# A change to a kernel

A Trainium2 kernel in raw Bass. Each change is traced through the code before it is run; then its result is given, and at the end why.

## The inputs

From the reference program:

~~~python
D_MODEL = 1024
BATCH = 1
SEQ = 512
DEPTH = 1
GRID_W = 64
HEAD_DIM = 64
NA_HEADS = 8
NA_WIN_H = 8
NA_WIN_W = 16
GQA_HEADS = 8
GQA_KV_HEADS = 2
Q_BLOCK = 128
ROPE_THETA = 10000.0
PEER_HEADS = 8
PEER_NKEYS = 128
PEER_EXPERTS = PEER_NKEYS * PEER_NKEYS
PEER_QDIM = 256
PEER_HALF = PEER_QDIM // 2
PEER_TOPK = 16
PEER_CHUNK = 128
EPS = 1e-6
NA_WIDTH = NA_HEADS * HEAD_DIM
GQA_Q_WIDTH = GQA_HEADS * HEAD_DIM
GQA_KV_WIDTH = GQA_KV_HEADS * HEAD_DIM
IN_SPLITS = (NA_WIDTH, NA_WIDTH, NA_WIDTH, GQA_Q_WIDTH, GQA_KV_WIDTH, GQA_KV_WIDTH, D_MODEL, D_MODEL)
IN_WIDTH = sum(IN_SPLITS)
IN_SPLIT_POINTS = tuple(int(p) for p in np.cumsum(IN_SPLITS)[:-1])
PLE_DIM = 256
D_MIX_SSD = D_MODEL
D_MIX_CONV = D_MODEL
D_MIX = D_MIX_SSD + D_MIX_CONV
SSD_HEAD_DIM = 64
SSD_HEADS = D_MIX_SSD // SSD_HEAD_DIM
SSD_GROUPS = 2
HEADS_PER_GROUP = SSD_HEADS // SSD_GROUPS
D_STATE = 64
SSD_CONV_W = 4
CHUNK = 128
SSD_CONV_DIM = D_MIX_SSD + 2 * SSD_GROUPS * D_STATE
SC_CONV_W = 3
def setup_inputs(seed=0):
    out = dict(first_inputs(seed))
    for name, value in second_inputs(seed + 1).items():
        if name != "x":
            out[name + "_2"] = value
    return out
def setup_inputs(seed=0):
    import zlib
    import numpy as np
    out = dict(_drawn_inputs(seed))
    spreads = {}
    factors = {'gqa_q_norm_g': 3.447, 'gqa_k_norm_g': 3.252, 'ssd_conv_b_2': 3.496, 'd_skip_2': 2.843}
    for name, (base, spread) in spreads.items():
        noise = np.random.default_rng([zlib.crc32(name.encode()), seed]).standard_normal(out[name].shape)
        drawn = base * np.exp(spread * noise) if base else spread * noise
        out[name] = jnp.asarray(drawn.astype(out[name].dtype))
    for name, factor in factors.items():
        out[name] = (out[name] * factor).astype(out[name].dtype)
    return out
~~~

## The kernel

This version passes the check below. Parts that the changes do not touch are left out, as marked.

~~~python
from contextlib import ExitStack
import numpy as np
import concourse.bass as bass
from concourse import mybir
F32 = mybir.dt.float32
F32R = mybir.dt.float32r
U32 = mybir.dt.uint32
ALU = mybir.AluOpType
ACT = mybir.ActivationFunctionType
AX = mybir.AxisListType.X
P = 128
SEQ = 512
TT = SEQ // P
D = 1024
KT = D // P
EPS = 1e-6
GRID_W = 64
DH = 64
HEADS = 8
WIN_H, WIN_W = 8, 16
ATT_W = HEADS * DH
KV_HEADS = 2
KEYS = 2 * P
KEY0 = (0, P // 2, P + P // 2, SEQ - KEYS)
ROPE_THETA = 10000.0
PK = 128
PH = 8
TOPK = 16
EXPERTS = PK * PK
SLOTS = PH * TOPK
GT = TT - 1
DT = TT - 1
DN = DT * P
RG = 5
PAIRS = 5 * TOPK
E_SCORE, E_SLICES, E_LAST = (8, 13, 13, 10), 4, 2
EARLY = sum(E_SCORE) + DT * E_SLICES + E_LAST
LATE = PK - EARLY
DOTS_LINK, DOTS_TAIL = 9, (0, 13, 13, 5)
DOTS_TABLE = DT * DOTS_LINK + sum(DOTS_TAIL)
DOTS_FIRST = 10
HALF = P // 2
PIECES = 8
TABLED = 16 * PIECES * DT
SH = 16
SP_ = 64
SG = 2
HG = SH // SG
NS = 64
CONV_W, SC_W = 4, 3
XBC_TILES = (D + 2 * SG * NS) // P
PLE = 256
NEG = -1.0e30
# ... lines 54 to 60 stand in the diff
B_MIX = B_PQ + 4
B_PLE = B_MIX + 4
B_GATE = B_PLE + 1
NB = B_GATE + 2
WIN = 2048
RAW = 4
ZC = 256
I_XBC = 0
I_DT = XBC_TILES // 2
I_Z = I_DT + 1
I_SC = I_Z + D // ZC
NI = I_SC + 2 * KT
C_G1, C_G2, C_GPRE = 0, KT, 2 * KT
C_CW = 3 * KT
C_CB = C_CW + XBC_TILES * CONV_W
C_SW = C_CB + XBC_TILES
NCOL = C_SW + KT * SC_W
T_ID, T_TRI, T_IOTA, T_COS = 0, P, 2 * P, 3 * P
T_SIN = T_COS + TT * DH
NTAB = T_SIN + TT * DH
R_GQK = 0
R_DTB = R_GQK + ATT_W + KV_HEADS * DH
# ... lines 83 to 85 left out
def bc(ap, n):
    return ap.unsqueeze(len(ap.shape)).broadcast_to(list(ap.shape) + [n])
def by_col(ap):
    return ap.rearrange("p (r c) -> p c r", c=GRID_W)
def col_rows(ap):
    return ap.rearrange("p (c r) -> p c r", r=SEQ // GRID_W)
def mid(ap, n):
    return ap.unsqueeze(1).broadcast_to([ap.shape[0], n, ap.shape[1]])
class Core:
    def __init__(self, nc, ctx, t):
        self.nc, self.t = nc, t
        sb = lambda name, shape, dt=F32: ctx.enter_context(nc.sbuf_tensor(name, shape, dt))
        self.X = sb("x_res", [P, TT, D])
        self.XT = sb("XT", [P, KT, SEQ])
        self.tab = sb("tab_sb", [P, NTAB])
        self.cols = sb("cols_sb", [P, NCOL])
        self.rows = sb("rows_sb", [P, NROW])
# ... lines 103 to 105 left out
        self.half = sb("half", [P, 48])
        self.bank = [ctx.enter_context(nc.psum_tensor(f"bank{i}", [P, 512], F32)) for i in range(8)]
        self.w_loaded = [ctx.enter_context(nc.semaphore(f"w_loaded{i}")) for i in range(RING)]
        self.ur = sb("ur", [P, 2, KT * P])
        self.ar = sb("ar", [P, 2, SEQ])
        self.squared, self.meaned, self.rooted, self.scaled, self.turned, self.out_a, self.out_d = signals(
            nc, ctx, "squared meaned rooted scaled turned out_a out_d")
        self.row_in = signals(nc, ctx, "row_in0 row_in1 row_in2 row_in3")
        self.const_in, self.step = signals(nc, ctx, "const_in step")
        self.steps = 0
        self.xhi, self.xlo, self.whi, self.wlo, self.stored = signals(nc, ctx, "x_hi x_lo w_hi w_lo o_stored")
        self.ident = self.tab[:, T_ID:T_ID + P]
        self.tri = self.tab[:, T_TRI:T_TRI + P]
        self.iota = self.tab[:, T_IOTA:T_IOTA + P]
    def ring(self, ctx, name):
        self.W = ctx.enter_context(self.nc.sbuf_tensor(name, [P, RING, WBLK], F32))
    def w(self, b, n, cols=P):
        return self.W[:, b % RING, 0:n].rearrange("p (k c) -> p k c", c=cols)
    def load_w(self, sp, b):
        sp.dma_start(self.W[:, b % RING, :], self.t["w_stream"][b]).then_inc(self.w_loaded[b % RING], 16)
    def link(self, dve, ins):
        self.steps += 1
        ins.then_inc(self.step, 1)
        dve.wait_ge(self.step, self.steps)
    def wait_w(self, pe, b):
        pe.wait_ge(self.w_loaded[b % RING], 16 * (b // RING + 1))
def signals(nc, ctx, names):
    return [ctx.enter_context(nc.semaphore(n)) for n in names.split()]
N_FIRST, N_EXPERTS, N_FINAL, N_PRE, N_POST = range(5)
def norm_sums(act, c, src, junk, made=None, at=0):
    for tt in range(TT):
        if made is not None:
            act.wait_ge(made, at + tt + 1)
        act.activation(junk[:, tt], src[:, tt], ACT.Square, accum_out=c.ss[:, tt:tt + 1]).then_inc(c.squared, 1)
def norm_rsqrt(pool, c, n):
    pool.wait_ge(c.squared, (n + 1) * TT)
# ... lines 142 to 149 stand in the diff
ROWS_X, ROWS_BIAS, ROWS_RAW = (0,) * RAW, (1, 1, 1, 1), (5, 5, 1, 1)
def transposes_pe(pe, c, src, n):
    pe.wait_ge(c.scaled, SCALED[n])
    for kt in range(KT):
        if kt >= 4:
            pe.wait_ge(c.out_d if kt % 2 else c.out_a, n * KT // 2 + kt // 2 - 1)
        for tt in range(TT):
            mm = pe.transpose(c.bank[kt % 4][:, tt * P:(tt + 1) * P], src[:, tt, kt * P:(kt + 1) * P], c.ident)
        mm.then_inc(c.turned, 1)
def transposed_pe(pe, c, n):
    pe.wait_ge(c.out_a, (n + 1) * KT // 2)
    pe.wait_ge(c.out_d, (n + 1) * KT // 2)
def gains_act(act, c, col, n):
    for kt in range(0, KT, 2):
        act.wait_ge(c.turned, n * KT + kt + 1)
        act.activation(c.XT[:, kt], c.bank[kt % 4][:], ACT.Copy, scale=1.0 if col is None else c.cols[:, col + kt:col + kt + 1]).then_inc(c.out_a, 1)
def gains_dve(dve, c, col, n):
    for kt in range(1, KT, 2):
        dve.wait_ge(c.turned, n * KT + kt + 1)
        gain = 1.0 if col is None else c.cols[:, col + kt:col + kt + 1]
        dve.tensor_scalar(c.XT[:, kt], c.bank[kt % 4][:], gain, None, ALU.mult).then_inc(c.out_d, 1)
# ... lines 171 to 190 stand in the diff
            elif g < 8:
                copy(QK[:, i, ATT_W:], src[:, 0:P], 1.0)
                copy(a.vb[:, i], src[:, P:2 * P], 1.0).then_inc(sem, 1)
# ... lines 194 to 267 stand in the diff
                halves = lambda x: x.rearrange("p (h s f w) -> p h s f w", s=2, f=2, w=DH // 4)
                sin = c.tab[:, T_SIN + tt * DH:T_SIN + (tt + 1) * DH].rearrange("p (s f w) -> p s f w", s=2, f=2)
# ... lines 270 to 277 stand in the diff
                    cut = slice(256 * n0, 256 * n0 + 256)
# ... lines 279 to 319 stand in the diff
    PR = 4
    with ExitStack() as ctx:
        Pr = ctx.enter_context(nc.sbuf_tensor("Pr", [P, PR, SEQ], F32))
        PT = ctx.enter_context(nc.sbuf_tensor("PT", [P, PR, TT, P], F32))
        bias = ctx.enter_context(nc.sbuf_tensor("bias_sb", [P, 2, TT * KEYS], F32))
        vp = ctx.enter_context(nc.sbuf_tensor("v_cols", [P, 2 * TT - 1, ATT_W], F32))
        mx = ctx.enter_context(nc.sbuf_tensor("mx", [P, UNITS], F32))
        nm = ctx.enter_context(nc.sbuf_tensor("nm", [P, UNITS], F32))
        rs = ctx.enter_context(nc.sbuf_tensor("rs", [P, UNITS], F32))
        ri = ctx.enter_context(nc.sbuf_tensor("ri", [P, UNITS], F32))
        scored, maxed, negated, expd, turned, pt_a, pt_d, weighed, inverted, y_out, v_placed = signals(
            nc, ctx, "scored maxed negated expd turned2 pt_a pt_d weighed inverted y_out v_place")
        block = ctx.enter_context(nc.Block())
        psS, psT, psY = c.bank[0:3], c.bank[3:6], c.bank[6:8]
        @block.sync
        def _(sp):
            rows = t["va"].rearrange("(r c) d -> c r d", c=GRID_W)
            for at in range(2 * TT - 1):
                sp.dma_start(vp[:, at], rows[at * 8:at * 8 + 16]).then_inc(v_placed, 16)
            for h in range(HEADS):
                if h >= 2:
                    sp.wait_ge(negated, TT * (HEADS + h - 1))
                sp.dma_start(bias[:, h % 2], t["bias"][h]).then_inc(c.row_in[h % 2], 16)
        def head(at):
            return (at + HEADS) % (2 * HEADS)
        def width(u):
            return SEQ if u < HEADS * TT else KEYS
# ... lines 347 to 349 left out
        def _(pe):
            for i in range(UNITS + 3):
                if i < UNITS:
# ... lines 353 to 356 left out
                    if h < HEADS:
                        qT, kT = a.qz[:, h], a.kT[:, h // 2, KEY0[q]:KEY0[q] + KEYS]
                    else:
                        qT, kT = a.qzb[:, h - HEADS], a.kTb[:]
                    pe.matmul(psS[i % 3][:, 0:width(i)], qT[:, q * P:(q + 1) * P], kT, start=True, stop=True).then_inc(scored, 1)
                u = i - 2
                if 0 <= u < UNITS:
# ... lines 364 to 366 left out
                    for kt in range(width(u) // P):
                        mm = pe.transpose(psT[u % 3][:, kt * P:(kt + 1) * P], Pr[:, u % PR, kt * P:(kt + 1) * P], c.ident)
                    mm.then_inc(turned, 1)
                u = i - 3
                if 0 <= u < UNITS:
# ... lines 372 to 378 left out
                    last = width(u) // P - 1
# ... lines 380 to 387 left out
        def _(dve):
            for i in range(UNITS + 4):
                u = i - 3
                if 0 <= u < UNITS and u % 2:
                    dve.wait_ge(turned, u + 1)
                    if u >= PR:
                        dve.wait_ge(weighed, u - PR + 1)
                    dve.tensor_copy(PT[:, u % PR].rearrange("p a b -> p (a b)")[:, 0:width(u)], psT[u % 3][:, 0:width(u)]).then_inc(pt_d, 1)
                if i < UNITS:
# ... lines 397 to 399 left out
                    if h < HEADS:
                        if q == 0:
                            dve.wait_ge(c.row_in[h % 2], 16 * (ROWS_BIAS[h % 2] + h // 2 + 1))
                        dve.wait_ge(turned, i - PR + 1)
                        dve.tensor_tensor_reduce(Pr[:, i % PR, 0:KEYS], psS[i % 3][:, 0:KEYS], bias[:, h % 2, q * KEYS:(q + 1) * KEYS], 1.0, LOWEST,
                                                 ALU.add, ALU.max, mx[:, i:i + 1]).then_inc(maxed, 1)
                        dve.wait_ge(maxed, i + 1 - HEADS * TT)
                        dve.tensor_scalar(nm[:, i:i + 1], mx[:, i:i + 1], -1.0, None, ALU.mult).then_inc(negated, 1)
                    else:
                        dve.tensor_reduce(nm[:, i:i + 1], psS[i % 3][:], AX, ALU.max, negate=True).then_inc(negated, 1)
                u = i - 4
                if u >= 0 and u % TT == TT - 1:
                    at = u // TT
                    h, cut = head(at), slice(TT * at, TT * (at + 1))
                    dve.wait_ge(expd, TT * (at + 1))
                    dve.reciprocal(ri[:, cut], rs[:, cut]).then_inc(inverted, 1)
                    dve.wait_ge(inverted, at + 1)
                    dve.wait_ge(weighed, TT * (at + 1))
                    dve.tensor_tensor(a.y[:, :, h * DH:(h + 1) * DH], psY[at % 2][:, 0:TT * DH].rearrange("p (t w) -> p t w", w=DH),
                                      bc(ri[:, cut], DH), ALU.mult).then_inc(y_out, 1)
        @block.scalar
        def _(act):
            for i in range(UNITS + 3):
                u = i - 3
                if 0 <= u < UNITS and u % 2 == 0:
                    act.wait_ge(turned, u + 1)
                    if u >= PR:
                        act.wait_ge(weighed, u - PR + 1)
                    act.activation(PT[:, u % PR].rearrange("p a b -> p (a b)")[:, 0:width(u)], psT[u % 3][:, 0:width(u)], ACT.Copy).then_inc(pt_a, 1)
                if i < UNITS:
                    act.wait_ge(negated, i + 1)
                    if PR <= i < HEADS * TT:
                        act.wait_ge(turned, i - PR + 1)
                    src = psS[i % 3][:] if i < HEADS * TT else Pr[:, i % PR, 0:KEYS]
                    act.activation(Pr[:, i % PR, 0:width(i)], src, ACT.Exp, bias=nm[:, i:i + 1], accum_out=rs[:, i:i + 1]).then_inc(expd, 1)
def phase_merge(c, a, gat):
    nc = c.nc
    with ExitStack() as ctx:
        sb = lambda name, shape, dt=F32: ctx.enter_context(nc.sbuf_tensor(name, shape, dt))
        yT, mT = sb("yT", [P, KT, SEQ]), sb("mT", [P, KT, SEQ])
        sg = c.ur[:].rearrange("p r (j t) -> p r j t", j=2)
        Xh, Xl = sb("X1h", [P, KT, SEQ], F32R), sb("X1l", [P, KT, SEQ], F32R)
        PIECE = KT * P
        Wh = [sb(f"Ph{i}", [P, PIECE], F32R) for i in range(2)]
        Wl = [sb(f"Pl{i}", [P, PIECE], F32R) for i in range(2)]
        (grp, gated, halfd, merged, xg, added) = signals(
            nc, ctx, "m_grp gated halved merged x_grp x_added")
        block = ctx.enter_context(nc.Block())
        GP = 2 * KT
        OP = 4
# ... lines 450 to 452 left out
        def piece(i):
            b, part = (B_MERGE + i // 2, i % 2) if i < GP else (B_OUT + (i - GP) // OP, (i - GP) % OP)
            return b, c.W[:, b % RING, part * PIECE:(part + 1) * PIECE]
        def hi(act, i):
            b, src = piece(i)
            c.wait_w(act, b)
            if 2 <= i < GP + 2:
                act.wait_ge(grp, 4 * ((i - 2) // 2) + i % 2 + 1)
            elif i >= GP + 2:
                nh, part = divmod(i - 2 - GP, OP)
                act.wait_ge(xg, nh * OG + (OG if part == OP - 1 else part + 1))
            act.activation(Wh[i % 2][:], src, ACT.Copy).then_inc(c.whi, 1)
        def lo(dve, i):
            dve.wait_ge(c.whi, W_MERGE + i + 1)
            dve.tensor_tensor(Wl[i % 2][:], piece(i)[1], Wh[i % 2][:].bitcast(F32), ALU.subtract).then_inc(c.wlo, 1)
        @block.sync
        def _(sp):
            sp.dma_start(gat.x[:], c.t["norm2"]).then_inc(c.const_in, 16)
            for b in range(5, B_PQ):
                if b < B_OUT:
                    sp.wait_ge(grp, 4 * (b - B_MERGE + 1))
# ... lines 474 to 477 left out
        def _(pe):
# ... lines 479 to 486 left out
            for m in range(KT):
# ... lines 488 to 492 left out
                for j in range(2):
                    pe.wait_ge(c.wlo, W_MERGE + 2 * m + j + 1)
                    for k in range(KT):
                        cut = slice(k * P, (k + 1) * P)
# ... lines 497 to 506 left out
            for nh in range(2):
                for part in range(OP):
                    i = GP + nh * OP + part
                    pe.wait_ge(c.wlo, W_MERGE + i + 1)
                    for tt in range(TT):
                        tok, ps = slice(tt * P, (tt + 1) * P), c.bank[4 * nh + tt][:]
                        for k2 in range(KT // OP):
                            k, cut = part * (KT // OP) + k2, slice(k2 * 512, (k2 + 1) * 512)
# ... lines 515 to 590 left out
class Early:
# ... lines 592 to 599 left out
        for half in range(2):
# ... lines 601 to 609 left out
    def products(self, pe, n, bank, part=0, parts=1):
        c, r = self.c, n % 2
        if part == 0:
            pe.wait_ge(self.u_in[n % 3], 16 * (n // 3 + 1))
            if n >= 2:
                pe.wait_ge(self.gelud, n - 1)
        for k in range(part * KT // parts, (part + 1) * KT // parts):
            mm = pe.matmul(c.bank[bank + r][:, 0:DN], self.bufs[n % 3][:, k * P:(k + 1) * P], c.XT[:, k, 0:DN], start=k == 0, stop=k == KT - 1)
        if part == parts - 1:
            mm.then_inc(self.done, 1)
# ... lines 620 to 625 left out
class Gathered:
    def __init__(self, c, ctx):
        sb = lambda name, shape, dt=F32: ctx.enter_context(c.nc.sbuf_tensor(name, shape, dt))
# ... lines 629 to 633 left out
        self.rows, self.ready, self.gelud, self.gated, self.used = signals(c.nc, ctx, "ga_rows ga_ready ga_gelud ga_gated ga_used")
# ... lines 635 to 647 left out
    def add(self, dve, k, to):
# ... lines 649 to 653 left out
def phase_query(c, SC):
    nc = c.nc
    NQ = 2 * PH
    with ExitStack() as ctx:
        sb = lambda name, shape, dt=F32: ctx.enter_context(nc.sbuf_tensor(name, shape, dt))
        Xh, Xl = sb("Xqh", [P, KT, SEQ], F32R), sb("Xql", [P, KT, SEQ], F32R)
        Wh = [sb(f"Qh{i}", [P, KT, P], F32R) for i in range(2)]
        Wl = [sb(f"Ql{i}", [P, KT, P], F32R) for i in range(2)]
# ... lines 662 to 665 left out
        def piece(g):
            return c.w(B_PQ + g // 4, KT * 512, 512)[:, :, g % 4 * P:(g % 4 + 1) * P]
# ... lines 668 to 680 left out
        def _(pe):
            for g in range(NQ + 1):
                if g < NQ:
# ... lines 684 to 686 left out
                    h, l, ps = Wh[g % 2], Wl[g % 2], c.bank[g % 4][:]
# ... lines 688 to 701 left out
                for tt in range(TT):
                    cut = slice(tt * P, (tt + 1) * P)
# ... lines 704 to 706 left out
        def _(act):
            copy = lambda o, i: act.activation(o, i, ACT.Copy)
            def hi(g):
                if g < NQ:
                    c.wait_w(act, B_PQ + g // 4)
                    if g >= 2:
                        act.wait_ge(qg, g - 1)
                    act.activation(Wh[g % 2][:], piece(g), ACT.Copy).then_inc(c.whi, 1)
# ... lines 715 to 726 left out
        def _(dve):
            def lo(g):
                if g < NQ:
                    dve.wait_ge(c.whi, W_QUERY + g + 1)
                    dve.tensor_tensor(Wl[g % 2][:], piece(g), Wh[g % 2][:].bitcast(F32), ALU.subtract).then_inc(c.wlo, 1)
# ... lines 732 to 743 left out
def phase_table(c, ijg, early, SC, gat):
# ... lines 745 to 747 left out
    S = 2 * Q
    NSL = P // S
# ... lines 750 to 752 left out
    with ExitStack() as ctx:
        stage = ctx.enter_context(nc.sbuf_tensor("stage", [P, 2, PK, HALF], F32))
# ... lines 755 to 758 left out
        flat = c.W[:].rearrange("p a b -> p (a b)")
# ... lines 760 to 767 left out
        rows = [view(D) for _ in range(RG - 2)]
# ... lines 769 to 779 left out
        part = S2.bitcast(U32).rearrange("p (n s) -> p n s", s=SLOTS)
# ... lines 781 to 787 left out
        def _(sp):
# ... lines 789 to 791 left out
            def store(half, first, last):
                sp.wait_ge(copied, NSL * (half + 1))
                for j in range(first, last):
                    cut = slice(j * PK // PIECES, (j + 1) * PK // PIECES)
                    pairs = slice(j * PK // PIECES // 2, (j + 1) * PK // PIECES // 2)
                    src = stage[:, half % 2, cut].rearrange("p (a b) t -> p a (b t)", b=2)
# ... lines 798 to 823 left out
        def _(pe):
            def products(e, n):
                for i in range(n):
                    early.products(pe, e + i, EB)
# ... lines 828 to 858 left out
        def _(act):
# ... lines 860 to 865 left out
            def turned(n):
# ... lines 867 to 869 left out
            def weigh(j):
                act.wait_ge(hot_made, 2 * j + 2)
                for k in range(ON_ACT):
                    one = hot[0][j % 2][:, k]
                    last = act.activation(one, one, ACT.Copy, scale=ijg[:, 2, j * S + k:j * S + k + 1])
                last.then_inc(weighed_a, 1)
            def slices(tt, e):
                weigh(tt * NSL)
                for s in range(NSL):
                    j = tt * NSL + s
                    half = 2 * j // NSL
# ... lines 881 to 916 left out
            def link(ins):
                c.steps += 1
                ins.then_inc(c.step, 1)
                if count["dot"] < count["room"]:
                    dots(1)
                dve.wait_ge(c.step, c.steps)
# ... lines 923 to 1028 left out
    index = [EARLY + lates[p] if late[p] else p - lates[p] for p in range(PK)]
    reads = [sum(not late[q] for q in range(p % RV, p + 1, RV)) for p in range(PK)]
    with ExitStack() as ctx:
        sb = lambda name, shape, dt=F32: ctx.enter_context(nc.sbuf_tensor(name, shape, dt))
        Xh, Xl = sb("Xh", [P, KT, DN], F32R), sb("Xl", [P, KT, DN], F32R)
# ... lines 1034 to 1219 left out
        HN = ctx.enter_context(nc.sbuf_tensor("HN2", [P, TT, D], F32))
# ... lines 1221 to 1258 left out
        sb = lambda name, shape: ctx.enter_context(nc.sbuf_tensor(name, shape, F32))
# ... lines 1260 to 1266 left out
def phase_mixer_in(c, m_, raw):
    nc = c.nc
    with ExitStack() as ctx:
        sb = lambda name, shape, dt=F32: ctx.enter_context(nc.sbuf_tensor(name, shape, dt))
        Xh, Xl = sb("X2h", [P, KT, SEQ], F32R), sb("X2l", [P, KT, SEQ], F32R)
        Wh = [sb(f"Wh{i}", [P, WIN], F32R) for i in range(2)]
        Wl = [sb(f"Wl{i}", [P, WIN], F32R) for i in range(2)]
# ... lines 1274 to 1280 left out
        zero, grp, padded, convd, silud, dto, c_out, z_out, vdone, aexp, sexp, sln, sstep = signals(
# ... lines 1282 to 1316 left out
            def w(b, stride, at, n):
                return lambda k: tuple(x[b % 2][:, k * stride + at:k * stride + at + n] for x in (Wh, Wl))
# ... lines 1319 to 1346 left out
        def _(act):
            def hi(b):
                if b < NI:
                    raw.wait(act, b)
                    if b >= 2:
                        act.wait_ge(grp, done(b - 2))
                    act.activation(Wh[b % 2][:], raw.slot[b % RAW], ACT.Copy).then_inc(c.whi, 1)
# ... lines 1354 to 1393 left out
        def _(dve):
            link = lambda ins: c.link(dve, ins)
            def lo(b):
                if b < NI:
                    dve.wait_ge(c.whi, W_PRE + b + 1)
                    dve.tensor_tensor(Wl[b % 2][:], raw.slot[b % RAW], Wh[b % 2][:].bitcast(F32), ALU.subtract).then_inc(c.wlo, 1)
# ... lines 1400 to 1403 left out
            for n in range(NX):
# ... lines 1405 to 1412 left out
                for k in range(1, CONV_W):
                    ins = dve.scalar_tensor_tensor(out=o, in0=pad[:, n % 2, k:k + SEQ], scalar=tap(k), in1=o, op0=ALU.mult, op1=ALU.add)
# ... lines 1415 to 1461 left out
def phase_scan(c, m_):
    nc, t = c.nc, c.t
    GW = HG * SP_
    UN = TT * SG
    with ExitStack() as ctx:
        sb = lambda name, shape: ctx.enter_context(nc.sbuf_tensor(name, shape, F32))
# ... lines 1468 to 1476 left out
        E = sb("E", [P, 2, HG, P])
        cbm = sb("cbm", [P, 2, P])
        st = sb("st", [P, GW])
        tmp = sb("tmp", [P, GW])
# ... lines 1481 to 1491 left out
        heads = lambda x: x.rearrange("p (h w) -> p h w", w=SP_)
# ... lines 1493 to 1502 left out
        def _(pool):
            pool.memset(ones[:], 1.0).then_inc(pooled, 1)
            def chunk(cc):
                pool.wait_ge(x_out, 2 * cc + 2)
                pool.wait_ge(x_outd, cc + 1)
                for g in range(SG):
                    cut = slice(g * GW, (g + 1) * GW)
# ... lines 1510 to 1532 left out
        def _(pe):
# ... lines 1534 to 1548 left out
            def decays(v):
                cc, g = divmod(v, SG)
                rows, tok = slice(64 * g, 64 * g + 64), slice(cc * P, (cc + 1) * P)
# ... lines 1552 to 1559 left out
            def half(v):
# ... lines 1561 to 1569 left out
            for v in range(UN):
                cc, g = divmod(v, SG)
                rows, tok = slice(64 * g, 64 * g + 64), slice(cc * P, (cc + 1) * P)
# ... lines 1573 to 1623 left out
        def _(dve):
# ... lines 1625 to 1633 left out
            for g in range(SG):
                last = dve.tensor_copy(dec[64 * g:64 * g + 64], etot[64 * g:64 * g + 64, :, g * HG:(g + 1) * HG])
            link(last)
            def decays(v):
# ... lines 1638 to 1642 left out
                for h in range(HG):
                    last = dve.tensor_scalar(E[:, v % 2, h], c.bank[h // 4][:, (h % 4) * P:(h % 4 + 1) * P],
                                             acs[:, 0, cc, g * HG + h:g * HG + h + 1], 0.0, ALU.subtract, ALU.min)
                last.then_inc(unit, 1)
            decays(0)
            for v in range(UN):
# ... lines 1649 to 1652 left out
                dve.tensor_tensor(E[:, v % 2], E[:, v % 2], mid(cbm[:, v % 2], HG), ALU.mult).then_inc(mt, 1)
# ... lines 1654 to 1660 left out
                dve.tensor_tensor(yo, c.bank[3][:], yo, ALU.add).then_inc(yv, 1)
                if g == SG - 1 and cc + 1 < TT:
# ... lines 1663 to 1665 left out
                    else:
# ... lines 1667 to 1670 left out
                        dve.tensor_tensor(st[:], c.bank[5][:], st[:], ALU.add).then_inc(stv, 1)
            dve.wait_ge(yroot, 1)
            dve.wait_ge(c.const_in, CONST_SSD)
            for v in range(UN):
                cc, g = divmod(v, SG)
                cut = slice(g * GW, (g + 1) * GW)
                last = dve.scalar_tensor_tensor(out=y[:, cc, cut], in0=y[:, cc, cut], scalar=sgn[:, 2, v:v + 1], in1=nrm[:, cut],
                                                op0=ALU.mult, op1=ALU.mult)
                if g == SG - 1:
                    last.then_inc(yn, 1)
            for kt in range(1, KT, 2):
                dve.wait_ge(c.turned, T_SCAN * KT + kt + 1)
                dve.tensor_copy(yT(kt), c.bank[kt % 4][:]).then_inc(c.out_d, 1)
def phase_mixer_out(c, m_):
    nc, t = c.nc, c.t
    with ExitStack() as ctx:
# ... lines 1687 to 1689 left out
        (in0, grp, out0, s1, s2, pg, gg, gsig, xo) = signals(
            nc, ctx, "o_in0 o_grp o_out o_s1 o_s2 o_pg o_gg o_gsig o_xo")
# ... lines 1692 to 1696 left out
        def _(sp):
            sp.dma_start(pT[:], t["pT"]).then_inc(in0, 16)
            sp.dma_start(npost[:], t["norm_post"]).then_inc(c.const_in, 16)
            for nh in range(2):
                sp.wait_ge(grp, TT * (nh + 1))
# ... lines 1702 to 1709 left out
        def _(pe):
            for nh in range(2):
# ... lines 1712 to 1714 left out
                for tt in range(TT):
                    for k in range(KT):
                        mm = pe.matmul(c.bank[4 * nh + tt][:], yssdT[:, k, tt * P:(tt + 1) * P], w[:, k], start=k == 0, stop=k == KT - 1)
                    mm.then_inc(grp, 1)
# ... lines 1719 to 1732 left out
            for g in range(GR):
# ... lines 1734 to 1739 left out
                tok = slice(tt * P, (tt + 1) * P)
                w = c.w(B_GATE + nh, KT * 512, 512)
                for k in range(KT):
                    mm = pe.matmul(c.bank[g % 4][:], c.XT[:, k, tok], w[:, k], start=k == 0, stop=k == KT - 1)
# ... lines 1744 to 1747 left out
        def _(act):
            norm_sums(act, c, MX, junk, out0, TT)
            gains_act(act, c, None, T_POST)
# ... lines 1751 to 1759 left out
        def _(dve):
            for g in range(GR):
                nh, tt = divmod(g, TT)
                mx = MX[:, tt, nh * 512:(nh + 1) * 512]
                dve.wait_ge(grp, g + 1)
                dve.tensor_tensor(mx, c.bank[g][:], mx, ALU.add).then_inc(out0, 1)
            dve.wait_ge(c.rooted, N_POST + 1)
            dve.wait_ge(c.const_in, CONST_POST)
            for tt in range(TT):
                dve.tensor_scalar(MX[:, tt], MX[:, tt], c.rn[:, tt:tt + 1], None, ALU.mult).then_inc(s1, 1)
            for tt in range(TT):
                dve.wait_ge(s1, tt + 1)
                dve.tensor_tensor(MX[:, tt], MX[:, tt], npost[:], ALU.mult).then_inc(s2, 1)
            for tt in range(TT):
                dve.wait_ge(s2, tt + 1)
                dve.tensor_tensor(c.X[:, tt], c.X[:, tt], MX[:, tt], ALU.add).then_inc(c.scaled, 1)
            gains_dve(dve, c, None, T_POST)
            for g in range(GR):
                nh, tt = divmod(g, TT)
                xs = c.X[:, tt, nh * 512:(nh + 1) * 512]
                dve.wait_ge(pg, g + 1)
                dve.wait_ge(gsig, g + 1)
                c.link(dve, dve.tensor_tensor(gt[:, g % 2], c.bank[4 + g % 4][:], gt[:, g % 2], ALU.mult))
                dve.tensor_tensor(xs, xs, gt[:, g % 2], ALU.add).then_inc(xo, 1)
class Attention:
    def __init__(self, c, ctx):
        self.y = ctx.enter_context(c.nc.sbuf_tensor("y", [P, TT, 2 * ATT_W], F32))
# ... lines 1787 to 1794 stand in the diff
def build(nc, t, upto=99):
    with ExitStack() as ctx:
        c = Core(nc, ctx, t)
# ... lines 1798 to 1804 stand in the diff
                    a = Attention(c, att)
                    with ExitStack() as inputs:
                        a.inputs(c, inputs)
                        phase_project(c, a)
                        if upto >= 2:
# ... lines 1810 to 1815 stand in the diff
                if upto >= 5:
                    phase_table(c, ijg, early, SC, gat)
            if upto >= 6:
                phase_experts(c, early, gat)
        with ExitStack() as mix:
            m_ = Mixer(nc, mix)
            with ExitStack() as first:
                raw = Raw(c, first)
                if upto >= 7:
                    phase_between(c, raw)
                if upto >= 8:
                    phase_mixer_in(c, m_, raw)
            if upto >= 9:
                c.ring(mix, "W2")
                if upto >= 9:
                    phase_scan(c, m_)
                if upto >= 10:
                    phase_mixer_out(c, m_)
        if upto < 10:
            dumped = ctx.enter_context(nc.semaphore("dumped"))
            with nc.Block() as block:
                @block.sync
                def _(sp):
                    sp.dma_start(t["out"].rearrange("(t p) d -> p t d", p=P), c.X[:] if upto != 1 else c.XT[:].rearrange("p a b -> p (a b)").rearrange("p (t d) -> p t d", t=TT)).then_inc(dumped, 16)
                    sp.wait_ge(dumped, 16)
def _rows(w, cols, k=None):
    w = w[:, cols]
    return w.reshape(w.shape[0] // P, P, w.shape[1]).transpose(1, 0, 2)
def _tables():
# ... lines 1845 to 1848 left out
    nf = DH // 4
    inv = (np.float32(ROPE_THETA) ** (-np.arange(nf, dtype=np.float32) / np.float32(nf))).astype(np.float32)
    tok = np.arange(SEQ)
    for s, pos in enumerate((tok // GRID_W, tok % GRID_W)):
        ang = pos.astype(np.float32)[:, None] * inv[None, :]
        co, si = np.cos(ang).astype(np.float32), np.sin(ang).astype(np.float32)
        for f in range(2):
            at = s * 2 * nf + f * nf
            for tt in range(TT):
                rows = slice(tt * P, (tt + 1) * P)
                tab[:, T_COS + tt * DH + at:T_COS + tt * DH + at + nf] = co[rows]
                tab[:, T_SIN + tt * DH + at:T_SIN + tt * DH + at + nf] = si[rows] * (1 if f else -1)
    return tab
def _bias(rpb):
    rows = SEQ // GRID_W
# ... lines 1864 to 1873 left out
def pack(x, norm1_g, w_in, na_rpb, gqa_q_norm_g, gqa_k_norm_g, w_proj_a, w_proj_b, w_out, norm2_g,
# ... lines 1875 to 1887 left out
    cut = lambda a, n: slice(a, a + n)
# ... lines 1889 to 1911 left out
    cols = np.zeros((P, NCOL), np.float32)
# ... lines 1913 to 1929 left out
def kernel(**inputs):
# ... lines 1931 to 1934 left out
    for name, a in pack(**{k: np.asarray(v) for k, v in inputs.items()}).items():
        a = np.ascontiguousarray(a)
        arrays[f"in_{name}"] = a
        tensors[name] = nc.dram_tensor(f"in_{name}", a.shape, mybir.dt.from_np(a.dtype), kind="ExternalInput").ap()
    tensors["va"] = nc.dram_tensor("va_rows", (SEQ, ATT_W), F32).ap()
    tensors["early"] = nc.dram_tensor("early", (EARLY, P, DN), F32).ap()
    tensors["gates"] = nc.dram_tensor("gates", (2 * DT, PK // 2, PK, 2, HALF), F32).ap()
    tensors["out"] = nc.dram_tensor("out_x", (SEQ, D), F32, kind="ExternalOutput").ap()
# ... lines 1943 to 1945 left out
~~~

## The check

Each version is built for the chip and then run in the instruction-level simulator with its race detector on. The run must end, and the outputs must be finite and agree with the reference within bounds. A version can fail by a data race, a semaphore race, a deadlock, NaN or inf, wrong values, a read of memory that it has not written, or a refusal by the build. The simulator fills memory that was never written with NaN and refuses most reads of bytes that still belong to an earlier tile. The race detector takes semaphore waits and drains, with what follows from them, as order. Queue order serves between TensorE's matmuls and transposes, except in the row-tile case below; on another engine it does not order a compute instruction's write after an earlier compute instruction's read, whatever the distance. It also counts as data races, when nothing orders them, two engines on one PSUM bank and 32-partition quadrant, reads included; two matmuls from different row tiles of one tiling mode into one bank and quadrant; and two Pool instructions in which different Q7 cores both read or both write the same 16 partitions, the cores being counted from each operand's start partition. A wait on an engine's compute instruction covers its earlier compute instructions. Most reads of SBUF or PSUM bytes last written under another tensor's name are refused, padding included.

## Change 1, to the kernel above

~~~diff
--- before.py
+++ after.py
@@ -54,7 +54,7 @@
 LOWEST = -3.4028235e38
 WBLK = 4096
 RING = 3
-B_QB, B_KVB, B_VA, B_QA, B_KA = range(5)
+B_QB, B_KVB, B_VA, B_KA, B_QA = range(5)
 B_MERGE = 5
 B_OUT = B_MERGE + KT
 B_PQ = B_OUT + 2
@@ -142,8 +142,12 @@
     pool.tensor_scalar(c.ms[:], c.ss[:], 1.0 / D, EPS, ALU.mult, ALU.add).then_inc(c.meaned, 1)
     pool.wait_ge(c.meaned, n + 1)
     pool.tensor_tensor(c.rn[:], c.ms[:], c.half[:, 0:TT], ALU.pow).then_inc(c.rooted, 1)
-S_FIRST, S_MERGED, S_QUERY, S_EXPERTS, S_PRE = (KT * i for i in range(5))
-W_MERGE, W_QUERY, W_PRE = 0, 2 * KT + 2 * 4, 2 * KT + 2 * 4 + 2 * PH
+S_PROJECT, S_FIRST, S_MERGED, S_QUERY, S_EXPERTS, S_PRE = (KT * i for i in range(6))
+IN_PIECE = 512
+IN_PIECES = [(b, part) for b in range(5) for part in range(4 if b == B_KVB else 8)]
+W_MERGE = len(IN_PIECES)
+W_QUERY = W_MERGE + 2 * KT + 2 * 4
+W_PRE = W_QUERY + 2 * PH
 T_FIRST, T_MERGE, T_EXPERTS, T_PRE, T_SCAN, T_POST = range(6)
 SCALED = {T_FIRST: TT, T_EXPERTS: 2 * TT, T_PRE: 3 * TT, T_POST: 4 * TT}
 CONST_FIRST, CONST_GAIN2, CONST_KEYS, CONST_FINAL, CONST_SSD, CONST_POST = 48, 64, 80, 96, 112, 128
@@ -171,20 +175,31 @@
 def phase_project(c, a):
     nc, t = c.nc, c.t
     with ExitStack() as ctx:
-        HN = ctx.enter_context(nc.sbuf_tensor("HN", [P, TT, D], F32))
-        QK = ctx.enter_context(nc.sbuf_tensor("QK", [P, TT, ATT_W + P], F32))
-        S1 = ctx.enter_context(nc.sbuf_tensor("S1", [P, TT, ATT_W + P], F32))
+        HN = a.y
+        Xh, Xl = (ctx.enter_context(nc.sbuf_tensor(n, [P, KT, SEQ], F32R)) for n in ("X0h", "X0l"))
+        Wh = [ctx.enter_context(nc.sbuf_tensor(f"Ih{i}", [P, IN_PIECE], F32R)) for i in range(3)]
+        Wl = [ctx.enter_context(nc.sbuf_tensor(f"Il{i}", [P, IN_PIECE], F32R)) for i in range(3)]
+        hs = ctx.enter_context(nc.sbuf_tensor("hs", [P, 3, 40], F32))
+        WIDE = TT * (ATT_W + P)
+        QK, S1 = (a.kq[:, i * WIDE:(i + 1) * WIDE].rearrange("p (t w) -> p t w", t=TT) for i in range(2))
         S2 = a.y[:, :, P:P + ATT_W + P]
         KR = a.y[:, :, 0:P]
-        hs = ctx.enter_context(nc.sbuf_tensor("hs", [P, 3, 40], F32))
-        (grp, grp_a, grp_d, set0, hsum, hroot, roped, rturn, rout, rout_d, va_kept) = signals(
-            nc, ctx, "grp grp_a grp_d set0 hsum hroot roped rturn rout rout_d va_kept")
-        qpad = HN[:].rearrange("p t (h w) -> p t h w", w=P)
+        (grp, grp_a, grp_d, set0, hsum, hroot, roped, rturn, rout, rout_d, va_kept, pieced) = signals(
+            nc, ctx, "grp grp_a grp_d set0 hsum hroot roped rturn rout rout_d va_kept pieced")
+        qpad = a.qz[:].rearrange("p h s -> p (h s)").rearrange("p (t h w) -> p t h w", t=TT, w=P)
         block = ctx.enter_context(nc.Block())
-        GROUPS, SHARED = 5 * TT, 2 * TT
+        SHARED = 2 * TT
         HR = HEADS + KV_HEADS
+        N = len(IN_PIECES)
+        TURN = IN_PIECES.index((B_QA, 1))
+        ends = {i: b for i, (b, part) in enumerate(IN_PIECES) if i + 1 == N or IN_PIECES[i + 1][0] != b}
+        def piece(i):
+            b, part = IN_PIECES[i]
+            return c.W[:, b % RING, part * IN_PIECE:(part + 1) * IN_PIECE]
+        def bank(g):
+            return c.bank[4 * (1 - g // 4 % 2) + g % 4]
         def project_out(g, copy, sem):
-            src = c.bank[4 + g % 4]
+            src = bank(g)
             i = g % 4
             if g < 4:
                 copy(QK[:, i, 0:ATT_W], src[:], 1.0).then_inc(sem, 1)
@@ -194,74 +209,124 @@
             elif g < 12:
                 copy(a.va[:, i], src[:], 1.0).then_inc(sem, 1)
             elif g < 16:
+                copy(col_rows(a.kT[:, i]), by_col(src[:]), 1.0).then_inc(sem, 1)
+            else:
                 copy(col_rows(a.qz[0:64, 2 * i]), by_col(src[0:64, :]), DH ** -0.5)
                 copy(col_rows(a.qz[64:128, 2 * i + 1]), by_col(src[64:128, :]), DH ** -0.5).then_inc(sem, 1)
-            else:
-                copy(col_rows(a.kT[:, i]), by_col(src[:]), 1.0).then_inc(sem, 1)
         @block.sync
         def _(sp):
             for tt in range(TT):
                 sp.dma_start(c.X[:, tt], t["x"][tt * P:(tt + 1) * P, :]).then_inc(c.row_in[tt], 16)
+            c.load_w(sp, 0)
             for to, name in ((c.tab, "tab"), (c.cols, "cols"), (c.rows, "rows")):
                 sp.dma_start(to[:], t[name]).then_inc(c.const_in, 16)
-            for b in range(RING):
+            for b in range(1, RING):
                 c.load_w(sp, b)
             for b in range(5):
                 sp.wait_ge(grp, 4 * (b + 1))
                 c.load_w(sp, b + RING)
-            sp.wait_ge(grp_a, 12 - SHARED // 2)
-            sp.dma_start(t["va"].rearrange("(t p) d -> p t d", p=P), a.va[:]).then_inc(va_kept, 16)
+                if b == B_VA:
+                    sp.wait_ge(grp_a, 12 - SHARED // 2)
+                    sp.dma_start(t["va"].rearrange("(t p) d -> p t d", p=P), a.va[:]).then_inc(va_kept, 16)
             sp.wait_ge(va_kept, 16)
         @block.scalar
         def _(act):
+            copy = lambda o, i, s: act.activation(o, i, ACT.Copy, scale=s)
+            def hi(i):
+                c.wait_w(act, IN_PIECES[i][0])
+                if i - 3 in ends:
+                    act.wait_ge(grp, 4 * (ends[i - 3] + 1))
+                elif i >= 3:
+                    act.wait_ge(pieced, i - 2 - IN_PIECES[i - 3][0])
+                act.activation(Wh[i % 3][:], piece(i), ACT.Copy).then_inc(c.whi, 1)
+            def out(b):
+                for g in range(4 * b, 4 * b + 4, 2 if b in (B_QB, B_KVB, B_QA) else 1):
+                    act.wait_ge(grp, g + 1)
+                    if g == 12:
+                        act.wait_ge(roped, 1)
+                    if g == 16:
+                        act.wait_ge(set0, 4)
+                    project_out(g, copy, grp_a)
             for tt in range(TT):
                 act.wait_ge(c.row_in[tt], 16)
                 act.activation(HN[:, tt], c.X[:, tt], ACT.Square, accum_out=c.ss[:, tt:tt + 1]).then_inc(c.squared, 1)
+            for i in range(3):
+                hi(i)
             act.wait_ge(c.const_in, CONST_FIRST)
-            gains_act(act, c, C_G1, T_FIRST)
-            for g in [*range(0, SHARED, 2), *range(SHARED, GROUPS)]:
-                act.wait_ge(grp, g + 1)
-                if g == SHARED:
-                    act.wait_ge(set0, 2)
-                project_out(g, lambda o, i, s: act.activation(o, i, ACT.Copy, scale=s), grp_a)
-            for h in range(0, HEADS, 2):
-                act.wait_ge(rturn, h + 1)
-                act.activation(a.qzb[:, h], c.bank[h % 4][:], ACT.Copy, scale=DH ** -0.5).then_inc(rout, 1)
-            act.wait_ge(rturn, HEADS + 1)
-            act.activation(a.kTb, c.bank[HEADS % 4][:], ACT.Copy).then_inc(rout, 1)
+            for k in range(KT):
+                act.wait_ge(c.turned, T_FIRST * KT + k + 1)
+                act.activation(Xh[:, k], c.bank[k % 4][:], ACT.Copy, scale=c.cols[:, C_G1 + k:C_G1 + k + 1]).then_inc(c.xhi, 1)
+            for i in range(3, N):
+                hi(i)
+                if i - 3 in ends:
+                    out(ends[i - 3])
+                if i == TURN + 3:
+                    for h in range(0, HEADS, 2):
+                        act.wait_ge(rturn, h + 1)
+                        act.activation(a.qzb[:, h], c.bank[h % 4][:], ACT.Copy, scale=DH ** -0.5).then_inc(rout, 1)
+                    act.wait_ge(rturn, HEADS + 1)
+                    act.activation(a.kTb, c.bank[HEADS % 4][:], ACT.Copy).then_inc(rout, 1)
+            out(B_QA)
         @block.gpsimd
         def _(pool):
             pool.memset(c.half[:], -0.5).then_inc(set0, 1)
             pool.memset(a.qz[:], 0.0).then_inc(set0, 1)
             pool.wait_ge(set0, 2)
             norm_rsqrt(pool, c, N_FIRST)
-            pool.wait_ge(c.turned, KT)
-            pool.memset(HN[:], 0.0).then_inc(set0, 1)
             pool.wait_ge(hsum, 1)
             pool.tensor_scalar(hs[:, 1], hs[:, 0], 1.0 / DH, EPS, ALU.mult, ALU.add).then_inc(set0, 1)
-            pool.wait_ge(set0, 4)
+            pool.wait_ge(set0, 3)
             pool.tensor_tensor(hs[:, 2], hs[:, 1], c.half[:, 0:40], ALU.pow).then_inc(hroot, 1)
+            pool.wait_ge(rturn, HEADS)
+            pool.memset(a.qz[:], 0.0).then_inc(set0, 1)
         @block.vector
         def _(dve):
+            def lo(i):
+                dve.wait_ge(c.whi, i + 1)
+                dve.tensor_tensor(Wl[i % 3][:], piece(i), Wh[i % 3][:].bitcast(F32), ALU.subtract).then_inc(c.wlo, 1)
+            def out(b):
+                for g in range(4 * b + 1, 4 * b + 4, 2):
+                    dve.wait_ge(grp, g + 1)
+                    if b == B_QA:
+                        dve.wait_ge(set0, 4)
+                    project_out(g, lambda o, i, s: dve.tensor_scalar(o, i, s, None, ALU.mult), grp_d)
+            link = lambda ins: c.link(dve, ins)
             dve.wait_ge(c.rooted, N_FIRST + 1)
             for tt in range(TT):
                 dve.wait_ge(c.row_in[tt], 16)
                 dve.tensor_scalar(HN[:, tt], c.X[:, tt], c.rn[:, tt:tt + 1], None, ALU.mult).then_inc(c.scaled, 1)
             dve.wait_ge(c.const_in, CONST_FIRST)
-            gains_dve(dve, c, C_G1, T_FIRST)
-            for g in range(1, SHARED, 2):
-                dve.wait_ge(grp, g + 1)
-                project_out(g, lambda o, i, s: dve.tensor_scalar(o, i, s, None, ALU.mult), grp_d)
-            link = lambda ins: c.link(dve, ins)
+            for k in range(KT):
+                gain, turned = c.cols[:, C_G1 + k:C_G1 + k + 1], c.bank[k % 4]
+                dve.wait_ge(c.xhi, S_PROJECT + k + 1)
+                dve.tensor_scalar(c.XT[:, k], turned[:], gain, None, ALU.mult).then_inc(c.out_d if k % 2 else c.out_a, 1)
+                dve.scalar_tensor_tensor(out=Xl[:, k], in0=turned[:], scalar=gain, in1=Xh[:, k].bitcast(F32),
+                                         op0=ALU.mult, op1=ALU.subtract).then_inc(c.xlo, 1)
+                if k < 3:
+                    lo(k)
+            for i in range(3, 11):
+                lo(i)
+            out(B_QB)
+            for i in range(11, 14):
+                lo(i)
+            out(B_KVB)
+            lo(14)
             dve.wait_ge(grp_a, SHARED // 2)
             dve.wait_ge(grp_d, SHARED // 2)
-            flat = lambda x: x[:].rearrange("p t w -> p (t w)")
-            heads = lambda x: x[:].rearrange("p t (h w) -> p (t h) w", w=DH)
+            flat = lambda x: x.rearrange("p t w -> p (t w)")
+            heads = lambda x: x.rearrange("p t (h w) -> p t h w", w=DH)
+            rooted = lambda x: x.rearrange("p (t h) -> p t h", t=TT)
             link(dve.tensor_tensor(flat(S1), flat(QK), flat(QK), ALU.mult))
-            dve.tensor_reduce(hs[:, 0], heads(S1), AX, ALU.add).then_inc(hsum, 1)
+            lo(15)
+            dve.tensor_reduce(rooted(hs[:, 0]), heads(S1), AX, ALU.add).then_inc(hsum, 1)
+            for i in range(16, 20):
+                lo(i)
             dve.wait_ge(hroot, 1)
-            link(dve.tensor_tensor(heads(S1), heads(QK), bc(hs[:, 2], DH), ALU.mult))
-            link(dve.tensor_tensor(QK[:], S1[:], mid(c.rows[:, R_GQK:R_GQK + ATT_W + P], TT), ALU.mult))
+            link(dve.tensor_tensor(flat(S1).rearrange("p (h w) -> p h w", w=DH), flat(QK).rearrange("p (h w) -> p h w", w=DH), bc(hs[:, 2], DH), ALU.mult))
+            lo(20)
+            link(dve.tensor_tensor(QK, S1, mid(c.rows[:, R_GQK:R_GQK + ATT_W + P], TT), ALU.mult))
+            lo(21)
+            lo(22)
             for tt in range(TT):
                 cos = mid(c.tab[:, T_COS + tt * DH:T_COS + (tt + 1) * DH], HR)
                 dve.tensor_tensor(S1[:, tt].rearrange("p (h w) -> p h w", w=DH), QK[:, tt].rearrange("p (h w) -> p h w", w=DH), cos, ALU.mult)
@@ -270,8 +335,9 @@
                 for f in range(2):
                     s_f = sin[:, :, f].unsqueeze(1).broadcast_to([P, HR, 2, DH // 4])
                     last = dve.tensor_tensor(halves(S2[:, tt])[:, :, :, f], halves(QK[:, tt])[:, :, :, 1 - f], s_f, ALU.mult)
+                lo(23 + tt)
             link(last)
-            dve.wait_ge(set0, 3)
+            dve.wait_ge(set0, 2)
             for tt in range(TT):
                 for n0 in range(KV_HEADS):
                     o = qpad[:, tt, 4 * n0:4 * n0 + 4, 64 * n0:64 * n0 + 64]
@@ -279,41 +345,76 @@
                     dve.tensor_tensor(o, S1[:, tt, cut].rearrange("p (h w) -> p h w", w=DH),
                                       S2[:, tt, cut].rearrange("p (h w) -> p h w", w=DH), ALU.add)
                 last = dve.tensor_tensor(KR[:, tt], S1[:, tt, ATT_W:], S2[:, tt, ATT_W:], ALU.add)
+                if tt == 1:
+                    lo(27)
             last.then_inc(roped, 1)
+            for i in range(28, TURN + 4):
+                lo(i)
             for h in range(1, HEADS, 2):
                 dve.wait_ge(rturn, h + 1)
                 dve.tensor_scalar(a.qzb[:, h], c.bank[h % 4][:], DH ** -0.5, None, ALU.mult).then_inc(rout_d, 1)
+            for i in range(TURN + 4, N):
+                lo(i)
+            out(B_QA)
         @block.tensor
         def _(pe):
             pe.wait_ge(c.const_in, CONST_FIRST)
-            transposes_pe(pe, c, HN, T_FIRST)
-            transposed_pe(pe, c, T_FIRST)
-            for g in range(GROUPS):
-                ps = c.bank[4 + g % 4]
-                if g % 4 == 0:
-                    c.wait_w(pe, g // 4)
-                if g >= 4 + SHARED:
-                    pe.wait_ge(grp_a, g - 3 - SHARED // 2)
-                elif g >= 4:
-                    pe.wait_ge(grp_d if g % 2 else grp_a, g // 2 - 1)
-                if g >= 12:
-                    w = c.w(g // 4, KT * 512, 512)
-                    for k in range(KT):
-                        mm = pe.matmul(ps[:], w[:, k, (g % 4) * P:(g % 4 + 1) * P], c.XT[:, k], start=k == 0, stop=k == KT - 1)
-                else:
-                    width = 256 if 4 <= g < 8 else 512
-                    w, tt = c.w(g // 4, KT * width, width), g % 4
-                    for k in range(KT):
-                        mm = pe.matmul(ps[:, 0:width], c.XT[:, k, tt * P:(tt + 1) * P], w[:, k], start=k == 0, stop=k == KT - 1)
-                mm.then_inc(grp, 1)
-            pe.wait_ge(roped, 1)
-            for h in range(HEADS + 1):
-                if h >= 4:
-                    pe.wait_ge(rout_d if h % 2 else rout, h // 2 - 1)
+            pe.wait_ge(c.scaled, SCALED[T_FIRST])
+            for k in range(KT):
+                if k >= 4:
+                    pe.wait_ge(c.out_d if k % 2 else c.out_a, k // 2 - 1)
+                    pe.wait_ge(c.xlo, S_PROJECT + k - 3)
                 for tt in range(TT):
-                    src = qpad[:, tt, h] if h < HEADS else KR[:, tt]
-                    mm = pe.transpose(c.bank[h % 4][:, tt * P:(tt + 1) * P], src, c.ident)
-                mm.then_inc(rturn, 1)
+                    mm = pe.transpose(c.bank[k % 4][:, tt * P:(tt + 1) * P], HN[:, tt, k * P:(k + 1) * P], c.ident)
+                mm.then_inc(c.turned, 1)
+            def products(i):
+                b, part = IN_PIECES[i]
+                width = 256 if b == B_KVB else 512
+                ks = IN_PIECE // width
+                pe.wait_ge(c.wlo, i + 1)
+                if b == 0:
+                    pe.wait_ge(c.xlo, S_PROJECT + ks * (part + 1))
+                if part == 0 and b == 1:
+                    transposed_pe(pe, c, T_FIRST)
+                for n in range(4):
+                    g = 4 * b + n
+                    if part == 0:
+                        if 4 + SHARED <= g:
+                            pe.wait_ge(grp_a, g - 3 - SHARED // 2)
+                        elif g >= 8:
+                            pe.wait_ge(grp_d if g % 2 else grp_a, (g - 8) // 2 + 1)
+                    for k2 in range(ks):
+                        k = part * ks + k2
+                        first, last = k == 0, k == KT - 1
+                        if b in (B_KA, B_QA):
+                            cut = slice(k2 * 512 + n * P, k2 * 512 + (n + 1) * P)
+                            wh, wl, ps = Wh[i % 3][:, cut], Wl[i % 3][:, cut], bank(g)[:]
+                            pe.matmul(ps, wh, Xh[:, k], start=first, stop=False)
+                            pe.matmul(ps, wh, Xl[:, k], start=False, stop=False)
+                            mm = pe.matmul(ps, wl, Xh[:, k], start=False, stop=last)
+                        else:
+                            cut = slice(k2 * width, (k2 + 1) * width)
+                            wh, wl, ps = Wh[i % 3][:, cut], Wl[i % 3][:, cut], bank(g)[:, 0:width]
+                            xh = Xh[:, k, n * P:(n + 1) * P]
+                            pe.matmul(ps, xh, wh, start=first, stop=False)
+                            pe.matmul(ps, xh, wl, start=False, stop=False)
+                            mm = pe.matmul(ps, Xl[:, k, n * P:(n + 1) * P], wh, start=False, stop=last)
+                    if i in ends:
+                        mm.then_inc(grp, 1)
+                    elif n == 3:
+                        mm.then_inc(pieced, 1)
+            for i in range(N):
+                products(i)
+                if i == TURN:
+                    pe.wait_ge(roped, 1)
+                    pe.wait_ge(grp_a, 12)
+                    for h in range(HEADS + 1):
+                        if h >= 4:
+                            pe.wait_ge(rout_d if h % 2 else rout, h // 2 - 1)
+                        for tt in range(TT):
+                            src = qpad[:, tt, h] if h < HEADS else KR[:, tt]
+                            mm = pe.transpose(c.bank[h % 4][:, tt * P:(tt + 1) * P], src, c.ident)
+                        mm.then_inc(rturn, 1)
 def phase_attend(c, a):
     nc, t = c.nc, c.t
     UNITS = 2 * HEADS * TT
@@ -1787,8 +1888,9 @@
     def inputs(self, c, ctx):
         sb = lambda name, shape: ctx.enter_context(c.nc.sbuf_tensor(name, shape, F32))
         self.qz = sb("qz", [P, HEADS, SEQ])
-        self.kT = sb("kT", [P, HEADS // 2, SEQ])
-        self.qzb = sb("qzb", [P, HEADS, SEQ])
+        self.kq = sb("kq", [P, (HEADS // 2 + HEADS) * SEQ])
+        self.kT = self.kq[:, 0:HEADS // 2 * SEQ].rearrange("p (h s) -> p h s", s=SEQ)
+        self.qzb = self.kq[:, HEADS // 2 * SEQ:].rearrange("p (h s) -> p h s", s=SEQ)
         self.va = c.ur[:].rearrange("p r (a w) -> p (r a) w", w=ATT_W)
         self.kTb = c.ar[:, 0]
         self.vb = c.ar[:, 1].rearrange("p (t w) -> p t w", t=TT)
@@ -1798,7 +1900,6 @@
         with ExitStack() as tmp:
             gat = Gathered(c, tmp)
             early = Early(c, tmp)
-            ijg = tmp.enter_context(nc.sbuf_tensor("ijg", [P, 3, DN], F32))
             with ExitStack() as half:
                 c.ring(half, "W1")
                 with ExitStack() as att:
@@ -1810,6 +1911,7 @@
                             phase_attend(c, a)
                     if upto >= 3:
                         phase_merge(c, a, gat)
+                ijg = half.enter_context(nc.sbuf_tensor("ijg", [P, 3, DN], F32))
                 SC = half.enter_context(nc.sbuf_tensor("SC", [P, TT, 2 * PH, PK], F32))
                 if upto >= 4:
                     phase_query(c, SC)
~~~

### Trace

1. The hunks in order.
 - (a) Swaps `B_KA` and `B_QA`.
 - (b) Adds `S_PROJECT` and `IN_PIECES`; `W_MERGE` becomes the piece count, and the later offsets shift.
 - (c) `HN` becomes `a.y`, `QK`/`S1` become views of `a.kq`, and `qpad` becomes `a.qz`. New are `Xh`, `Xl`, three `Wh`, three `Wl`, semaphore `pieced` and `bank(g)`.
 - (d) SP moves the va store; ACT gets `hi`/`out`; Pool re-zeroes `qz`; DVE gets `lo`/`out`.
 - (e) PE does three F32R products per piece, with the rope transposes after piece `TURN`.
 - (f) `kT` and `qzb` become views of `kq`.
 - (g) `ijg` moves into `half`, after `att` closes.

2. Piece numbers. b0 holds 0-7, b1 8-11, b2 12-19, b3 20-27 and b4 28-35, so N = 36. `ends` is {7:0, 11:1, 19:2, 27:3, 35:4}, and `TURN` is 29. The `hi` calls cover 0-2 and 3-35. The `lo` calls cover 0-2, 3-10, 11-13, 14, 15, 16-19, 20, 21, 22, 23-26, 27, 28-32 and 33-35, each once and in order. So `whi` and `wlo` both end at 36 = `W_MERGE`, and `xhi` and `xlo` end at 8 = `S_FIRST`.

3. Can `hi(i)` overwrite `Wh[i % 3]` while piece i-3 is still read? `act.wait_ge(pieced, i - 2 - IN_PIECES[i - 3][0])`: for i=3 it is 1. For i=13 it is 10, and the non-end pieces through 10 are seven plus three. For i=32 it is 26, which is 30 pieces less 4 ends. After an end piece the wait is `grp` 4(b+1). PE began that piece after `wlo`, so DVE's read of the old `Wh` is also covered. `Wl` follows through `whi`. Closed.

4. First transposes. PE waits `c.out_d if k % 2 else c.out_a` at k//2-1 and `xlo` at k-3: for k=4 both are 1, for k=7 they are 2 and 4. ACT reads the bank first, DVE waits `xhi` and reads it twice, and `xlo` ends the second read. So bank k%4 never has two readers, and PE returns after both. `out_a` and `out_d` end at 4 each, which is what `transposed_pe` expects.

5. PSUM banks. `bank(g)` gives b0 banks 4-7, b1 0-3, b2 4-7, b3 0-3 and b4 4-7. Four groups stay open across pieces, but one per bank, so `start=first` clears only its own bank; the Trainium skill's PSUM page limits the clear to the 2 KiB bank and written quadrants.
 Reuse:
 - b1 follows `transposed_pe` and `xlo` 8 from part 7 of b0.
 - b2 waits 1,1,2,2 on `grp_a`/`grp_d`, which is QB drained.
 - b3 waits `grp_a` 5..8 only, while groups 5 and 7 were drained by DVE. Does anything order those? Piece 20 waits `wlo` 21, and `lo(20)` stands after DVE's `out(B_KVB)`; a wait on a compute instruction covers earlier compute instructions of that engine. Closed.
 - b4 waits `grp_a` 9..12, past VA's 8.

6. Rope transposes use banks 0-3 at i=29, where KA was. `pe.wait_ge(grp_a, 12)`: ACT counts 2+2+4+4 = 12 after KA, so the banks are empty. h=4 waits `rout` 1, h=5 `rout_d` 1, h=8 `rout` 3. Closed.

7. Do the `kq` views collide? `QK` is 0:2560, `S1` 2560:5120, `kT` 0:2048, `qzb` 2048:6144. ACT's KA copy overwrites `QK` only after `act.wait_ge(roped, 1)`, and `roped` sits on DVE's final add. The `qzb` writes wait `rturn`, which follows PE's `roped` wait. All bytes carry the one name `kq`.

8. `a.qz` as `qpad`. Pool zeroes it at `set0` 2 and DVE waits 2 before writing. PE transposes heads 0-7; Pool waits `rturn` 8, zeroes again and reaches `set0` 4. Pool's increments are half 1, qz 2, `hs` 3, qz 4, so `pool.wait_ge(set0, 3)` is right. Both ACT at g=16 and DVE wait 4 before QA writes. Closed.

9. `a.y` as `HN`. ACT's squares finish before `rooted`, and DVE writes after. PE's reads end before `turned` 8, which reaches DVE through `xhi`; `S2` and `KR` come much later. `S2` is columns 128:768 and `KR` 0:128, so they are disjoint. `link(last)` after `lo(26)` still waits on the last `S2` write. The preceding `link` on `QK` orders the rewriting of `S1` after its read.

10. Deadlock, tightest place. Piece 28 needs `grp_a` 12, which needs ACT's `out(B_KA)` after `hi(30)`; `hi(30)` needs only `grp` 16, piece 27. `out(B_KA)` needs `roped`. DVE reaches it after `lo(27)`, needing `hi(27)` and so piece 24, which is free. At i=29 PE needs `lo(29)`, behind `roped` and `hi(29)`. Then ACT's `hi(32)` needs piece 29, after which ACT drains the even heads; DVE's `lo(32)` needs `hi(32)` and then drains the odd ones. PE resumes with piece 30. `hi(22)` waits `grp` 12 before `out(B_VA)`, and piece 19 needs only `lo(19)`, issued before the `hroot` wait. SP's `grp_a` 8 follows `hi(22)`, whose block 3 was loaded at b=0. No cycle.

11. Ring. `load_w(b + RING)` waits `grp` 4(b+1); ACT's and DVE's reads precede that through `whi` and `wlo`. `va_kept` closes the va store before the block ends.

12. Space. Project now holds `qz` 16384 + `kq` 24576, `Xh`/`Xl` 32768, pieces 12288 and `hs` 480 = 86496 bytes above `y`. The old merge held six printed-size groups: `yT`, `mT`, `X1h`, `X1l` 65536 and pieces 16384, plus the early `ijg` 4608 = 86528. The remaining residents were the same, and that version built, so project fits by comparison. `ijg` is still alive for query and table, and its last printed user is `phase_table`.

13. Values and legality. KA and QA take weights as stationary and `Xh[:, k]` as moving; the others take tokens as stationary. hi·hi + hi·lo + lo·hi is summed, as in merge. `scalar_tensor_tensor` has one PSUM tensor input. Does the host stream follow the swap? The packing lines are left out; no printed line of the old code uses the names `B_QA` or `B_KA` besides their definition, so the packing is their likely user.

14. Forecast: the riskiest new access is KA's write into bank 1 after DVE's drain of group 5, closed by `pe.wait_ge(c.wlo, i + 1)` at piece 20. No fault was found; what remains is the unseen packing order. The version is expected to pass.

Verdict before the run: it passes the check (chance of passing: 86 in 100).

### Result

The version passed the check. It also gave the right result on a Trainium2 chip.

## Why change 1 passed

A near version failed with a data race:

~~~text
PsumBankConflict: PSUM bank conflict (core 0): Activation READ(bank0) and the earlier DVE READ(bank0) both use PSUM bank 0, partitions 0-31, and nothing orders them: the earlier instruction is DVE instruction #5 and engine Activation is only synchronized with DVE instructions through #4.
[cut]
~~~

From that version to this one:

~~~diff
--- before.py
+++ after.py
@@ -299,7 +299,6 @@
             for k in range(KT):
                 gain, turned = c.cols[:, C_G1 + k:C_G1 + k + 1], c.bank[k % 4]
-                dve.wait_ge(c.turned, T_FIRST * KT + k + 1)
+                dve.wait_ge(c.xhi, S_PROJECT + k + 1)
                 dve.tensor_scalar(c.XT[:, k], turned[:], gain, None, ALU.mult).then_inc(c.out_d if k % 2 else c.out_a, 1)
-                dve.wait_ge(c.xhi, S_PROJECT + k + 1)
                 dve.scalar_tensor_tensor(out=Xl[:, k], in0=turned[:], scalar=gain, in1=Xh[:, k].bitcast(F32),
                                          op0=ALU.mult, op1=ALU.subtract).then_inc(c.xlo, 1)
~~~

It holds because within each of the first eight transposes the PSUM bank `c.bank[k % 4]` has one reader at a time. ACT waits on `c.turned`, copies the bank into `Xh[:, k]` and increments `c.xhi`. DVE's `dve.wait_ge(c.xhi, S_PROJECT + k + 1)` now stands before the `tensor_scalar` into `c.XT`, so both DVE reads follow ACT's. `c.xlo` marks the second DVE read, and PE's `pe.wait_ge(c.xlo, S_PROJECT + k - 3)` holds the next transpose into that bank.

In the near version DVE's `tensor_scalar` waited only on `c.turned`, as ACT's copy does, and the `c.xhi` wait came after it. Nothing then ordered the two reads. The message says this: ACT reads bank0, DVE instruction #5 reads bank0, and ACT is synchronized with DVE only through #4. The four `HN` scalings reach ACT through `c.scaled` and `c.turned`, so #5 is likely the `tensor_scalar` for k=0.

The deciding rule is that two engines may not touch one bank and quadrant unordered, reads included. It is stated by the message, the check and the Trainium skill's PSUM page, which measured wrong data for colliding ScalarE and VectorE reads on trn2. The near version on a chip: not run.

The trace in hindsight. The forecast was right. Step 4 decided it: "ACT reads the bank first, DVE waits `xhi` and reads it twice" is the order the near version lacked. Step 14 ranked KA's write into bank 1 above it, though step 4 had closed the spot.

Step 10 says "`hi(30)` needs only `grp` 16"; `hi` also begins with `c.wait_w(act, IN_PIECES[i][0])`, here block 4. That load is issued after `grp` 8, so no cycle follows. The other numbers recount correctly.

Step 13 rested on left-out lines twice, for the packing order and for the likeness to merge's products; step 12's space comparison leaned on the old version having built. The pass settles the packing, the space and the absence of a deadlock; the chip run settles the result.

To carry over. When a change adds a second engine's read of a PSUM bank and quadrant, check that a wait on the first reader's semaphore, direct or through another engine, or a drain with what follows from it, orders the second engine's first read of that bank, not only a later one.
